# A change to a kernel

A Trainium2 kernel in raw Bass. Each change is traced through the code before it is run; then its result is given, and at the end why.

## The inputs

From the reference program:

~~~python
D_MODEL = 1024
BATCH = 1
SEQ = 512
DEPTH = 1
EPS = 1e-6
D_FF = 4 * D_MODEL
M_HEADS = 4
M_DV = D_MODEL // 8
M_DQK = M_DV // 2
M_CONV = 5
M_CHUNK = 128
A_HEADS = 4
A_NOPE = D_MODEL // 8
A_ROPE = D_MODEL // 16
A_DV = D_MODEL // 8
A_DH = A_NOPE + A_ROPE
Q_LORA = D_MODEL // 4
KV_LORA = D_MODEL // 8
ROPE_THETA = 10000.0
Q_BLOCK = 128
M_QK_W = M_HEADS * M_DQK
M_V_W = M_HEADS * M_DV
N_GATES = 4 * M_HEADS
D_MIX = M_HEADS * M_DV + A_HEADS * A_DV
IN_WIDTHS = (M_QK_W, M_QK_W, M_V_W, M_V_W, N_GATES, Q_LORA, KV_LORA, A_ROPE)
D_IN = M_QK_W * 2 + M_V_W * 2 + N_GATES + Q_LORA + KV_LORA + A_ROPE
MIX_WIDTH = D_MODEL
RET_HEADS = 4
RET_DK = MIX_WIDTH // (2 * RET_HEADS)
RET_DV = MIX_WIDTH // (2 * RET_HEADS)
RET_WIDTH = RET_HEADS * RET_DV
RET_CHUNK = 128
DIFF_HEADS = 4
DIFF_DQK = MIX_WIDTH // (4 * DIFF_HEADS)
DIFF_DV = 2 * DIFF_DQK
DIFF_WIDTH = DIFF_HEADS * DIFF_DV
IN_COLS = sum(IN_SPLITS)
IN_OFFSETS = [int(o) for o in np.cumsum(IN_SPLITS)[:-1]]
def setup_inputs(seed=0):
    out = dict(first_inputs(seed))
    for name, value in second_inputs(seed + 1).items():
        if name != "x":
            out[name + "_2"] = value
    return out
def setup_inputs(seed=0):
    import zlib
    import numpy as np
    out = dict(_drawn_inputs(seed))
    spreads = {}
    factors = {'g_mix_norm': 3.108,
     'conv_b': 23.535,
     'g_mlstm_out': 4.918,
     'g_cq': 8.0,
     'g_ckv': 8.0,
     'g_q': 8.0,
     'g_k': 8.0,
     'norm_mix_g_2': 3.096,
     'diff_subln_g_2': 34.26,
     'norm_ffn_g_2': 22.719,
     'final_norm_g_2': 7.124,
     'g_ffn_norm': 3.625}
    for name, (base, spread) in spreads.items():
        noise = np.random.default_rng([zlib.crc32(name.encode()), seed]).standard_normal(out[name].shape)
        drawn = base * np.exp(spread * noise) if base else spread * noise
        out[name] = __import__('jax').numpy.asarray(drawn.astype(out[name].dtype))
    for name, factor in factors.items():
        out[name] = (out[name] * factor).astype(out[name].dtype)
    return out
~~~

## The kernel

This version passes the check below. Parts that the changes do not touch are left out, as marked.

~~~python
from contextlib import ExitStack
import numpy as np
import concourse.bass as bass
from concourse import mybir
F32 = mybir.dt.float32
BF16 = mybir.dt.bfloat16
U32 = mybir.dt.uint32
I32 = mybir.dt.int32
ALU = mybir.AluOpType
ACT = mybir.ActivationFunctionType
AX = mybir.AxisListType
P = 128
T = 512
NT = T // P
D = 1024
KD = D // P
EPS = 1e-6
H = 4
DQK = 64
# ... lines 20 to 22 left out
A_NOPE, A_ROPE = 128, 64
# ... lines 24 to 32 left out
P_HEADS = 8
TOPK = 16
N_KEYS = 128
LAMBDA_INIT = 0.2
CW = 512
FF_GROUPS = D_FF // CW
EX_GROUPS = N_KEYS // 4
RING = 4
CONSTS = {}
def constant_table():
# ... lines 43 to 59 left out
    at, cols = 0, []
# ... lines 61 to 65 left out
    return np.concatenate(cols, axis=1)
TABLE = constant_table()
# ... lines 68 to 74 left out
class Steps:
    def __init__(self, eng, sem):
        self.eng, self.sem, self.n = eng, sem, 0
    def did(self, instruction):
        instruction.then_inc(self.sem, 1)
        self.n += 1
    def wait(self):
        self.eng.wait_ge(self.sem, self.n)
def build(nc, ins, out):
    ctx = ExitStack()
    with ctx:
        def sbuf(name, shape, dt=F32):
            return ctx.enter_context(nc.sbuf_tensor(name, shape, dt))
        def sem(name):
            return ctx.enter_context(nc.semaphore(name))
        x_sb = sbuf("x_sb", [P, NT, D])
        consts = sbuf("consts", [P, TABLE.shape[1]])
        ring = sbuf("ring", [P, RING, 4096])
# ... lines 93 to 100 stand in the diff
            at, n = CONSTS[name]
            a = consts[:, at:at + n]
# ... lines 103 to 108 left out
        def part(base, at, *shape, dt=F32):
            n = 1
            for s in shape:
                n *= s
            words = n if dt is not BF16 else n // 2
            a = base[:, at:at + words]
            if dt is not F32:
                a = a.bitcast(dt)
            if len(shape) > 1:
                names = "abcd"[:len(shape)]
                a = a.rearrange("p (%s) -> p %s" % (" ".join(names), " ".join(names)),
                                **dict(zip(names, shape)))
            return a
# ... lines 122 to 236 left out
        HT = 16
# ... lines 238 to 242 left out
        TB = 32
        gate_block = [part(split_words, 0, P, TB), part(split_words, 4096, P, TB)]
        SELECTED, GATED, EARLY, PRE = 25, 16, 11, 12
        pre_rows = part(arena, 18432, 2, D)
        u_words = u_split[:, :, :].rearrange("p h n -> p (h n)")
        pre_split = u_words[:, 0:4 * D].rearrange("p (b h n) -> p b h n", b=2, h=2)
        pre_turned = u_words[:, 4 * D:8 * D].rearrange("p (b h k e) -> p b h k e", b=2, h=2, k=KD)
        gelu_pre = part(consts, 2 * P, 3, T)
# ... lines 251 to 260 stand in the diff
        turned_dram = nc.dram_tensor("turned_table", (PRE, P, 8 * D), BF16, kind="Internal").ap()
        gate_dram = nc.dram_tensor("gate_matrix", (P, T // TB, N_KEYS, TB), F32, kind="Internal").ap()
        x_in = [sem(f"x_in{t}") for t in range(NT)]
        const_in, small_in, mix_in = sem("const_in"), sem("small_in"), sem("mix_in")
        ring_in = [sem(f"ring_in{i}") for i in range(RING)]
# ... lines 266 to 270 left out
        w_hi, w_lo, w_used = sem("w_hi"), sem("w_lo"), sem("w_used")
# ... lines 272 to 286 left out
        ff_a, ff_relu, ff_hi, ff_lo, ff_b, ff_add = (sem(f"ff_{n}") for n in ("a", "relu", "hi", "lo", "b", "add"))
# ... lines 288 to 296 left out
            sem("gate_in"), sem("gate_exp"), sem("picks_ready"), sem("picks_turned"), sem("picks_out"))
        hot_keys, hot_hi_done, hot_lo_done, gate_mm, gate_out = (
# ... lines 299 to 306 stand in the diff
        u_across = [sem("u_across0"), sem("u_across1")]
        gelu_stored = [sem(f"gelu_stored{j}") for j in range(3)]
# ... lines 309 to 312 left out
        S_OUT, S_FF, S_IN2, S_OUT2, S_WQ, S_EX = 0, 2, 18, 25, 27, 31
# ... lines 314 to 328 left out
        def arrived(j4, rounds):
            return 16 * rounds + 16 + (16 if j4 == 0 else 0)
        def ring_chunk(j, cols=CW):
            return ring[:, j % RING, 0:KD * cols].rearrange("p (k n) -> p k n", k=KD)
        def chunk_here(eng, j):
            eng.wait_ge(ring_in[j % RING], 16 if j < RING else arrived(j % RING, j // RING))
        def high(s2, k):
            return split[:, s2, 0, :].rearrange("p (k n) -> p k n", k=k)
        def low(s2, k):
            return split[:, s2, 1, :].rearrange("p (k n) -> p k n", k=k)
        def pre_place(g):
            return g % RING, 9 + g // RING
        def u_place(g):
            return 2 + g % 2, (g + 12) // 2
        def v_place(s):
            return s % 2, 12 + s // 2
        def down_group(s):
            return s if s >= 2 * EARLY else (s // 2, EARLY + s // 2)[s % 2]
        def turned_pre(g):
            return ring[:, g % RING, :].bitcast(BF16).rearrange("p (j h k e) -> p h j k e", j=4, h=2, k=KD)
        def up_bank(m):
# ... lines 350 to 358 stand in the diff
        def turn_bank(stage, k):
            return (0, 1, 2, 3, 0, 1, 6, 7)[k] if stage == "mix2" else (0, 1, 4, 5)[k % 4]
        def gate_banks(k):
            return ps[:, 2 * (k % 2):2 * (k % 2) + 2, :].rearrange("p b (t n) -> p (b t) n", t=4)
        SMALLS = 26
        block = ctx.enter_context(nc.Block())
        @block.sync
        def _(sp):
            for t in range(NT):
                sp.dma_start(x_sb[:, t, :], ins["x"][0, t * P:(t + 1) * P, :]).then_inc(x_in[t], 16)
            sp.wait_ge(filled, 4)
            sp.dma_start(gains[:, G_MIX:G_MIX + KD], ins["g_mix_norm"][0].rearrange("(p k) -> p k", k=KD)).then_inc(mix_in, 16)
            sp.dma_start(consts[:, :], ins["table"]).then_inc(const_in, 16)
            w_in = ins["w_in"][0].rearrange("(p k) n -> p k n", k=KD)
            for p, c in enumerate(Z_ORDER):
                n = z_width(c)
                sp.dma_start(ring_chunk(p, n), w_in[:, :, c * CW:c * CW + n]).then_inc(ring_in[p], 16)
# ... lines 376 to 471 left out
            def load_u(g):
                load_rows(peer_u, g, u_place(g)[0])
            def load_v(s):
                load_rows(peer_v, down_group(s), v_place(s)[0])
# ... lines 476 to 479 left out
            def load_gates(s):
                sp.dma_start(gates[:, s % 2, :, :, :], gate_dram[:, :, bass.ds(down_group(s) * 4, 4), :]).then_inc(gates_in[s % 2], 16)
            def load_gelu(g):
                for j in range(3):
                    sp.wait_ge(gelu_stored[j], 16 * ((4 * (g + 1) - j + 2) // 3))
                sp.dma_start(gelu_back, gelu_dram[:, g, :, :]).then_inc(gelu_in, 16)
# ... lines 486 to 489 left out
            def turn_rows(half):
                for h in range(2):
                    sp.dma_start_transpose(turned_u[:, h, 2 * half:2 * half + 2, :, :].rearrange("p j k e -> p (j k) e"),
                                           u_split[:, h, half * 2 * D:(half + 1) * 2 * D]).then_inc(u_across[half], 16)
# ... lines 494 to 504 left out
            for g in range(RING, 10):
                sp.wait_ge(ex_a, 4 * (g - RING) + 4)
                load_turned(g)
            for n in range(16):
                store_gates(n)
                if n in (3, 7):
                    g = 10 + n // 4
                    sp.wait_ge(ex_a, 4 * (g - RING) + 4)
                    load_turned(g)
                if n == 11:
                    sp.wait_ge(ex_a, 4 * 9)
# ... lines 516 to 521 left out
            sp.wait_ge(ex_a, 4 * 10)
            load_v(1)
            sp.wait_ge(ex_a, 4 * 11)
            load_u(12)
# ... lines 526 to 566 stand in the diff
                sp.wait_ge(out_ready, t + 1)
                sp.dma_start(out[0, t * P:(t + 1) * P, :], out_rows[:, t, :]).then_inc(out_stored, 16)
            sp.wait_ge(out_stored, 16 * NT)
        @block.gpsimd
        def _(pool):
# ... lines 572 to 609 left out
            for q in range(4):
                cols = slice(q * 1024, (q + 1) * 1024)
# ... lines 612 to 641 left out
            def split_low_quarters(s):
                pool.wait_ge(w_hi, s + 1)
                for q in range(4):
                    cols = slice(q * 1024, (q + 1) * 1024)
                    low_done = pool.tensor_tensor(split[:, s % 2, 1, cols], ring[:, (s + 5) % RING, cols], split[:, s % 2, 0, cols], ALU.subtract)
# ... lines 647 to 684 left out
            def sums(t):
                if t >= 2:
                    pool.wait_ge(picks_top, 2 * t - 2)
                four = [P, P_HEADS, TOPK, TOPK]
                pool.tensor_tensor(cand[:, t % 2, :, :, :], top_v[:, t, 0::2, :].unsqueeze(3).to_broadcast(four),
                                   top_v[:, t, 1::2, :].unsqueeze(2).to_broadcast(four), ALU.add).then_inc(cands, 1)
# ... lines 691 to 717 stand in the diff
        def _(act):
            own = Steps(act, own_a)
            squares = Steps(act, ssq_done)
            def sum_squares(src, spare, column):
# ... lines 722 to 728 left out
            for k in range(KD):
                act.wait_ge(turned, k + 1)
                act.activation(hT[:, k, :], bank(k % 2), ACT.Copy, scale=gains[:, G_MIX + k:G_MIX + k + 1]).then_inc(turned_hi, 1)
# ... lines 732 to 772 left out
            for i, b in enumerate((0, 1, 4)):
                act.wait_ge(turned, TURN["latent"] + i + 1)
                dst, gain = (cqT[:, i, :], G_CQ + i) if i < 2 else (ckvT, G_CKV)
# ... lines 776 to 944 left out
            def early_gelu(m):
# ... lines 946 to 950 left out
                act.dma_start(gelu_dram[:, m // 4, m % 4, :], gelu_pre[:, m % 3, :]).then_inc(gelu_stored[m % 3], 16)
            def gate_step(n):
# ... lines 953 to 956 left out
                act.activation(gate_block[n // 4 % 2][:, :, at:at + HB].rearrange("p n t -> p t n"),
                               gate_banks(n), ACT.Copy).then_inc(gate_out, 1)
# ... lines 959 to 969 left out
            def u_high(g, slot, rounds):
                act.wait_ge(ring_in[slot], arrived(slot, rounds))
                if not isinstance(g, int) or g > EARLY + 1:
# ... lines 973 to 1039 stand in the diff
            def turn(n, dst_bank, src):
                for t in range(NT):
                    mm = pe.transpose(bank(dst_bank)[:, t * P:(t + 1) * P], src(t), ident)
# ... lines 1043 to 1245 left out
            def three_pass(dst, hi, lo, w_hi_, w_lo_, steps, turning=None, low_pass=None):
                terms = [(a, b, k) for a, b in ((hi, w_hi_), (hi, w_lo_), (lo, w_hi_)) for k in range(steps)]
                for n, (a, b, k) in enumerate(terms):
                    if turning is not None and n < steps:
                        pe.wait_ge(turned_hi, TURN[turning] + k + 1)
                    if turning is not None and n // steps == low_pass:
                        pe.wait_ge(turned_lo, TURN_LO[turning] + k + 1)
                    mm = pe.matmul(dst, a(k), b(k), start=n == 0, stop=n == len(terms) - 1)
                return mm
# ... lines 1255 to 1382 left out
            def ret_value(h):
# ... lines 1384 to 1388 left out
                for c in range(NC):
                    dst = bank(5)[:, c * P:(c + 1) * P]
# ... lines 1391 to 1436 left out
            def half_query(n):
# ... lines 1438 to 1441 left out
                wh, wl = high(s % 2, KD), low(s % 2, KD)
# ... lines 1443 to 1468 left out
            def up_begins(g, j):
                if isinstance(g, int) and g < PRE:
                    if j == 0:
                        slot, rounds = pre_place(g)
# ... lines 1473 to 1480 stand in the diff
                for n, (a, b) in enumerate(terms):
                    mm = pe.matmul(up_bank(j), a, b, start=n == 0, stop=n == len(terms) - 1)
                mm.then_inc(ex_a, 1)
            def expert_up(g):
                for j in range(4):
                    up_tile(g, j)
            def gate_step(n):
# ... lines 1488 to 1490 left out
                for t in range(HB):
                    h, a, b = HB * n // HT % HOTS, (HB * n % HT + t) // 2, t % 2
                    dst = gate_banks(n)[:, t, :]
# ... lines 1494 to 1507 left out
            for m in range(SELECTED, SELECTED + GATED):
                up_begins(m // 4, m % 4)
                terms = up_terms(m // 4, m % 4)
                for q in range(4):
                    gate_step(4 * (m - SELECTED) + q)
                    for n in range(6 * q, 6 * q + 6):
                        mm = pe.matmul(up_bank(m), *terms[n], start=n == 0, stop=n == len(terms) - 1)
# ... lines 1515 to 1545 stand in the diff
            dve.wait_ge(rstd_done, 1)
            for t in range(NT):
                dve.tensor_scalar(xn1[:, t, :], x_sb[:, t, :], rstd[:, t:t + 1], None, ALU.mult).then_inc(xn_done, 1)
# ... lines 1549 to 1620 left out
            def running_max():
                own.wait()
                for i in range(NC):
# ... lines 1624 to 1630 left out
                    if i < NC - 1:
                        for d in range(2):
                            c = i if d == 0 else NC - 1 - i
                            last = c * P + (P - 1 if d == 0 else 0)
# ... lines 1635 to 2026 left out
            four = [P, P_HEADS, TOPK, TOPK]
# ... lines 2028 to 2056 left out
            dve.tensor_tensor(gateT[:, 1, :], bank(2), gateT[:, 0, :], ALU.subtract).then_inc(picks_out, 1)
            dve.wait_ge(picks_out, 3)
            four = [P, HT // 2, P, 2]
            numbers = iota2.unsqueeze(1).to_broadcast(four)
            for k in range(T // HT):
# ... lines 2062 to 2065 left out
                    dve.tensor_tensor(hot_2[:, h, :, :, :], numbers, by_token(keyT[:, 1, :]), ALU.is_equal).then_inc(hot_keys, 1)
                    dve.tensor_tensor(hot_1[:, h, :, :, :], numbers, by_token(keyT[:, 0, :]), ALU.is_equal).then_inc(hot_keys, 1)
                    dve.wait_ge(hot_keys, 2 * k + 1)
# ... lines 2069 to 2117 stand in the diff
                dve.scalar_tensor_tensor(out_rows[:, t, :], x_sb[:, t, :], rstd[:, t:t + 1], out_gain, ALU.mult, ALU.mult).then_inc(out_ready, 1)
            for t in range(NT):
                add_one(31, 2 * t)
                add_one(31, 2 * t + 1)
# ... lines 2122 to 2140 left out
~~~

## The check

Each version is built for the chip and then run in the instruction-level simulator with its race detector on. The run must end, and the outputs must be finite and agree with the reference within bounds. A version can fail by a data race, a semaphore race, a deadlock, NaN or inf, wrong values, a read of memory that it has not written, or a refusal by the build. The simulator fills memory that was never written with NaN and refuses most reads of bytes that still belong to an earlier tile.

## Change 1, to the kernel above

~~~diff
--- before.py
+++ after.py
@@ -93,8 +93,8 @@
         split = sbuf("split", [P, 2, 2, 4096], BF16)
         arena = sbuf("arena", [P, 20480])
         gains = sbuf("gains", [P, 64])
-        small = sbuf("small", [P, 640])
-        bcast = sbuf("bcast", [P, 656])
+        small = sbuf("small", [P, 624])
+        bcast = sbuf("bcast", [P, 1024])
         u_split = sbuf("u_split", [P, 2, 4096], BF16)
         ps = ctx.enter_context(nc.psum_tensor("ps", [P, 8, 512], F32))
         def const(name, **dims):
@@ -251,10 +251,18 @@
         gelu_back = part(arena, 8192, 4, T)
         gates = part(arena, 16384, 2, T // TB, 4, TB)
         turned_u = part(arena, 0, 2, 4, KD, P, dt=BF16)
-        gelu = part(arena, 10240, 2, T)
-        act_g = part(arena, 11264, 2, T)
-        ex_hi = part(arena, 12288, 2, 4, T, dt=BF16)
-        ex_lo = part(arena, 14336, 2, 4, T, dt=BF16)
+        whole_hi = part(arena, 10240, 4, T, dt=BF16)
+        whole_lo = part(arena, 11264, 4, T, dt=BF16)
+        part_hi = [part(arena, at, 7, 2, T // 2, dt=BF16) for at in (8192, 12288)]
+        part_lo = [part(arena, at + 1792, 7, 2, T // 2, dt=BF16) for at in (8192, 12288)]
+        even_copy = [part(arena, 11776, 2, T // 2), part(arena, 8192, 2, T // 2)]
+        last_hi = part(arena, 12288, 4, T, dt=BF16)
+        last_lo = part(arena, 13312, 4, T, dt=BF16)
+        sums_1 = [consts[:, 0:512], consts[:, 512:1024]]
+        sums_5 = [consts[:, 1024:1536], consts[:, 1536:2048]]
+        sums_6 = [bcast[:, 0:512], bcast[:, 512:1024]]
+        sums_7 = [small[:, 112:624], arena[:, 15872:16384]]
+        split_flat = split[:, :, :, :].rearrange("p s h n -> p (s h n)")
         out_gain = part(arena, 0, D)
         out_rows = part(arena, 4096, NT, D)
         gelu_dram = nc.dram_tensor("early_activations", (P, EARLY, 4, T), F32, kind="Internal").ap()
@@ -299,8 +307,10 @@
             sem("hot_keys"), sem("hot_hi_done"), sem("hot_lo_done"), sem("gate_mm"), sem("gate_out"))
         gate_stored = [sem("gate_stored0"), sem("gate_stored1")]
         gates_in = [sem("gates_in0"), sem("gates_in1")]
-        ex_a, ex_gelu, ex_mul, ex_hi_done, ex_lo_done, ex_b, ex_add = (
-            sem(n) for n in ("ex_a", "ex_gelu", "ex_mul", "ex_hi_done", "ex_lo_done", "ex_b", "ex_add"))
+        ex_a, ex_gelu, ex_mul, ex_b, ex_add = (sem(n) for n in ("ex_a", "ex_gelu", "ex_mul", "ex_b", "ex_add"))
+        whole_hi_done, whole_lo_done = sem("whole_hi_done"), sem("whole_lo_done")
+        part_hi_done, part_step, part_lo_done = sem("part_hi_done"), sem("part_step"), sem("part_lo_done")
+        v_hi, v_sums, v_lo = sem("v_hi"), sem("v_sums"), sem("v_lo")
         pre_hi, pre_lo = sem("pre_hi"), sem("pre_lo")
         pre_in, pre_across, pre_stored = ([sem(f"pre_{n}{b}") for b in range(2)] for n in ("in", "across", "stored"))
         u_split_hi, u_split_lo = sem("u_split_hi"), sem("u_split_lo")
@@ -350,9 +360,23 @@
             return bank((6, 7, 4, 5)[m % 4])
         def down_bank(b):
             return bank(b % 4)
-        def group_summed(eng, g):
-            if not isinstance(g, int) or g >= 2:
-                eng.wait_ge(ex_b, 8 * g - 7)
+        def outputs(s):
+            if not isinstance(s, int):
+                return 14 * s - 66
+            return 22 * (s // 2) + 8 * (s % 2) if s <= 2 * EARLY else 14 * s - 66
+        def down_summed(eng, s):
+            eng.wait_ge(ex_b, outputs(s + 1) + 1)
+        def product_summed(eng, s, i):
+            eng.wait_ge(ex_b, outputs(s) + (2 * i + 3))
+        def v_block(slot, e, c):
+            return ring[:, slot, :].rearrange("p (b e d) -> p e b d", b=2, e=2)[:, e, :, c * 512:(c + 1) * 512]
+        def part_place(i, h):
+            return split_flat[:, i * 2048 + h * 1024:i * 2048 + (h + 1) * 1024].rearrange("p (b d) -> p b d", b=2)
+        def half_place(c, h):
+            at = 8192 + c * 4096 + h * 2048
+            return split_flat[:, at:at + 2048].rearrange("p (j d) -> p j d", j=4)
+        def pair_banks(p):
+            return ps[:, (6, 4)[p]:(6, 4)[p] + 2, :].rearrange("p b (h t) -> p b h t", h=2)
         def z_place(n):
             p, r = divmod(n, 4)
             return (conv_in[:, r, 2:T + 2], v1[:, r, :], o1[:, r, :], tail[:, r, :])[Z_ORDER[p]]
@@ -526,41 +550,40 @@
             for i in range(EARLY):
                 g = EARLY + i
                 sp.wait_ge(ex_mul, 4 * (2 * i) + 4)
-                if i + 1 < EARLY:
-                    load_gelu(i + 1)
                 load_gates(2 * i + 2)
-                sp.wait_ge(w_lo, S_EX + 2 * i + 1)
+                sp.wait_ge(w_lo, S_EX + 2 * i + 2)
                 load_v(2 * i + 2)
                 if i == 0:
-                    sp.wait_ge(w_lo, S_EX + 2)
-                    load_v(3)
                     sp.wait_ge(ex_a, 4 * g + 4)
                     load_u(13)
-                    sp.wait_ge(ex_mul, 8)
-                    load_gates(3)
                 sp.wait_ge(u_split_lo, i + 1)
                 load_u(g + 3)
                 for half in range(2):
                     if i >= 1:
                         sp.wait_ge(ex_a, 4 * g + (2 * half + 2))
                     turn_rows(half)
-                if i >= 1:
-                    sp.wait_ge(w_lo, S_EX + 2 * i + 2)
+                sp.wait_ge(ex_mul, 4 * (2 * i + 1) + 4)
+                load_gates(2 * i + 3)
+                if i < EARLY - 1:
+                    sp.wait_ge(part_lo_done, 2 * i + 2)
+                    load_gelu(i + 1)
+                    sp.wait_ge(v_lo, 7 * i + 7)
                     load_v(2 * i + 3)
-                    sp.wait_ge(ex_mul, 4 * (2 * i + 1) + 4)
-                    load_gates(2 * i + 3)
-            for g in range(2 * EARLY, EX_GROUPS - 1):
-                sp.wait_ge(u_split_lo, g + 1 - EARLY)
-                if g + 3 < EX_GROUPS:
-                    load_u(g + 3)
-                for half in range(2):
-                    sp.wait_ge(ex_a, 4 * g + (2 * half + 2))
-                    turn_rows(half)
+            for g in range(2 * EARLY, EX_GROUPS):
+                if g < EX_GROUPS - 1:
+                    sp.wait_ge(u_split_lo, g + 1 - EARLY)
+                    if g + 3 < EX_GROUPS:
+                        load_u(g + 3)
+                    sp.wait_ge(ex_a, 4 * g + 2)
+                    turn_rows(0)
+                if g + 1 < EX_GROUPS:
+                    sp.wait_ge(v_lo, 7 * (g - 1 - EARLY))
+                    load_v(g + 1)
+                    sp.wait_ge(ex_a, 4 * g + 4)
+                    turn_rows(1)
                 if g + 2 < EX_GROUPS:
                     sp.wait_ge(ex_mul, 4 * g + 4)
                     load_gates(g + 2)
-                    sp.wait_ge(w_lo, g + (S_EX + 1))
-                    load_v(g + 2)
             sp.wait_ge(ex_a, 4 * EX_GROUPS)
             sp.dma_start(out_gain, ins["final_norm_g_2"].unsqueeze(0).to_broadcast([P, D])).then_inc(out_gain_in, 16)
             for t in range(NT):
@@ -691,27 +714,65 @@
             pool.wait_ge(key_tops, 2 * P_HEADS)
             for t in range(NT):
                 sums(t)
-            def v_low(s, slot, s2):
-                pool.wait_ge(w_hi, s + (S_EX + 1))
-                pool.tensor_tensor(split[:, s2, 1, :], ring[:, slot, :], split[:, s2, 0, :], ALU.subtract).then_inc(w_lo, 1)
+            def half_lows(i):
+                for c in range(2):
+                    pool.wait_ge(w_hi, S_EX + 2 * i + c + 1)
+                    for e in range(2):
+                        low_done = pool.tensor_tensor(half_place(c, 1)[:, e::2, :], v_block(0, e, c), half_place(c, 0)[:, e::2, :], ALU.subtract)
+                    low_done.then_inc(w_lo, 1)
             def u_low(g, slot):
                 pool.wait_ge(u_split_hi, g - EARLY)
-                pool.tensor_tensor(u_split[:, 1, :], ring[:, slot, :], u_split[:, 0, :], ALU.subtract).then_inc(u_split_lo, 1)
-            v_low(0, 0, 1)
-            v_low(1, 1, 0)
-            u_low(EARLY + 1, u_place(EARLY + 1)[0])
-            for i in range(1, EARLY):
-                v_low(2 * i, 0, 1)
+                for q in range(4):
+                    cols = slice(q * 1024, (q + 1) * 1024)
+                    low_done = pool.tensor_tensor(u_split[:, 1, cols], ring[:, slot, cols], u_split[:, 0, cols], ALU.subtract)
+                low_done.then_inc(u_split_lo, 1)
+            def block_low(l, n, i, block):
+                pool.wait_ge(v_hi, 7 * l + (n + 1))
+                pool.tensor_tensor(part_place(i, 1), block, part_place(i, 0), ALU.subtract).then_inc(v_lo, 1)
+            def first_blocks(l, slot):
+                b11, b12, b21, b22 = (v_block(slot, e, c) for e in range(2) for c in range(2))
+                block_low(l, 0, 0, b11)
+                pool.wait_ge(v_lo, 7 * l + 1)
+                pool.tensor_tensor(b11, b12, b11, ALU.subtract).then_inc(v_sums, 1)
+                block_low(l, 1, 2, b21)
+                pool.wait_ge(v_sums, 4 * l + 1)
+                pool.tensor_tensor(b12, b22, b12, ALU.subtract).then_inc(v_sums, 1)
+                block_low(l, 2, 1, b11)
+                pool.wait_ge(v_sums, 4 * l + 2)
+                block_low(l, 3, 3, b12)
+            def last_blocks(l, slot):
+                b11, b12, b21, b22 = (v_block(slot, e, c) for e in range(2) for c in range(2))
+                pool.wait_ge(v_hi, 7 * l + 3)
+                pool.wait_ge(v_lo, 7 * l + 3)
+                pool.tensor_tensor(b11, b22, b11, ALU.subtract).then_inc(v_sums, 1)
+                block_low(l, 4, 4, b22)
+                pool.wait_ge(v_sums, 4 * l + 3)
+                pool.tensor_tensor(b21, b11, b21, ALU.subtract).then_inc(v_sums, 1)
+                block_low(l, 5, 5, b11)
+                pool.wait_ge(v_sums, 4 * l + 4)
+                block_low(l, 6, 6, b21)
+            half_lows(0)
+            for i in range(EARLY):
+                first_blocks(i, 1)
+                if i >= 1:
+                    half_lows(i)
                 u_low(EARLY + 1 + i, u_place(EARLY + 1 + i)[0])
-                v_low(2 * i + 1, 1, 0)
+                last_blocks(i, 1)
+            u_low(23, 3)
+            first_blocks(11, 0)
             with pool.Fori(0, 4) as i:
-                u_low(2 * i + 23, 3)
-                v_low(2 * i + 22, 0, 1)
                 u_low(2 * i + 24, 2)
-                v_low(2 * i + 23, 1, 0)
-            u_low(31, 3)
-            v_low(30, 0, 1)
-            v_low(31, 1, 0)
+                last_blocks(2 * i + 11, 0)
+                first_blocks(2 * i + 12, 1)
+                u_low(2 * i + 25, 3)
+                last_blocks(2 * i + 12, 1)
+                first_blocks(2 * i + 13, 0)
+            last_blocks(19, 0)
+            pool.wait_ge(w_hi, S_EX + 2 * EARLY + 1)
+            for q in range(4):
+                cols = slice(q * 1024, (q + 1) * 1024)
+                low_done = pool.tensor_tensor(u_split[:, 1, cols], ring[:, 1, cols], u_split[:, 0, cols], ALU.subtract)
+            low_done.then_inc(w_lo, 1)
             for t in range(NT):
                 inverse_rms(1, D, 73 + t, t)
         @block.scalar
@@ -973,67 +1034,131 @@
                     for half in range(2):
                         act.wait_ge(u_across[half], 32 * g - 32 * (EARLY + 1))
                 act.activation(u_split[:, 0, :], ring[:, slot, :], ACT.Copy).then_inc(u_split_hi, 1)
-            def live_tiles(g, s, last):
-                group_summed(act, s)
-                for j in range(4):
-                    act.wait_ge(ex_a, 4 * g + (j + 1))
-                    if j >= 2:
-                        act.wait_ge(ex_mul, 4 * s + (j - 1))
-                    elif last is not None:
-                        act.wait_ge(ex_mul, 4 * last + (j + 3))
-                    act.activation(gelu[:, j % 2, :], up_bank(j), ACT.Gelu).then_inc(ex_gelu, 1)
-                    act.wait_ge(ex_mul, 4 * s + (j + 1))
-                    act.activation(ex_hi[:, s % 2, j, :], act_g[:, j % 2, :], ACT.Copy).then_inc(ex_hi_done, 1)
-            def steady_tiles(g, par):
-                group_summed(act, g)
-                for j in range(4):
-                    act.wait_ge(ex_a, 4 * g + (j + 1))
-                    act.wait_ge(ex_mul, 4 * g + max(j - 1, 0))
-                    act.activation(gelu[:, j % 2, :], up_bank(j), ACT.Gelu).then_inc(ex_gelu, 1)
-                    act.wait_ge(ex_mul, 4 * g + (j + 1))
-                    act.activation(ex_hi[:, par, j, :], act_g[:, j % 2, :], ACT.Copy).then_inc(ex_hi_done, 1)
-            def v_high(s, slot, rounds, s2):
+            def half_highs(i):
+                slot, rounds = v_place(2 * i)
                 act.wait_ge(ring_in[slot], arrived(slot, rounds))
-                group_summed(act, s)
-                act.activation(split[:, s2, 0, :], ring[:, slot, :], ACT.Copy).then_inc(w_hi, 1)
-            def stored_tiles(s):
-                group_summed(act, s)
-                for j in range(4):
-                    act.wait_ge(ex_mul, 4 * s + j + 1)
-                    act.activation(ex_hi[:, s % 2, j, :], act_g[:, j % 2, :], ACT.Copy).then_inc(ex_hi_done, 1)
+                for c in range(2):
+                    if i >= 1:
+                        product_summed(act, 2 * i - 1, 5 + c)
+                    src = ring[:, slot, :].rearrange("p (j d) -> p j d", j=4)[:, :, c * 512:(c + 1) * 512]
+                    act.activation(half_place(c, 0), src, ACT.Copy).then_inc(w_hi, 1)
+            def block_high(i, block):
+                act.activation(part_place(i, 0), block, ACT.Copy).then_inc(v_hi, 1)
+            def first_blocks(l, slot, rounds, past, between=None):
+                b11, b12, b21, b22 = (v_block(slot, e, c) for e in range(2) for c in range(2))
+                act.wait_ge(ring_in[slot], arrived(slot, rounds))
+                if past is not None:
+                    product_summed(act, past, 0)
+                block_high(0, b11)
+                if between is not None:
+                    between()
+                if past is not None:
+                    product_summed(act, past, 2)
+                block_high(2, b21)
+                act.wait_ge(v_sums, 4 * l + 1)
+                block_high(1, b11)
+                if past is not None:
+                    product_summed(act, past, 3)
+                act.wait_ge(v_sums, 4 * l + 2)
+                block_high(3, b12)
+            def fifth_sixth(l, slot, past):
+                b11, b12, b21, b22 = (v_block(slot, e, c) for e in range(2) for c in range(2))
+                if past is None:
+                    act.wait_ge(ex_b, outputs(2 * l) + 5)
+                else:
+                    product_summed(act, past, 5)
+                block_high(4, b22)
+                act.wait_ge(v_sums, 4 * l + 3)
+                block_high(5, b11)
+            def seventh(l, slot, past):
+                if past is None:
+                    down_summed(act, 2 * l)
+                else:
+                    down_summed(act, past)
+                act.wait_ge(v_sums, 4 * l + 4)
+                block_high(6, v_block(slot, 1, 0))
+            def live_gelu(g, j):
+                act.wait_ge(ex_a, 4 * g + (j + 1))
+                act.activation(up_bank(j), up_bank(j), ACT.Gelu).then_inc(ex_gelu, 1)
+            def part_high(s, l, buf, p, copy):
+                act.wait_ge(ex_mul, 4 * s + (2 * p + 2))
+                four = pair_banks(p)
+                act.activation(part_hi[buf][:, 0:2, p, :], four[:, :, 0, :], ACT.Copy)
+                act.activation(part_hi[buf][:, 2, p, :], four[:, 1, 1, :], ACT.Copy)
+                act.activation(even_copy[copy], four[:, 0, :, :], ACT.Copy).then_inc(part_hi_done, 1)
+            def part_sums_high(l, buf, p):
+                act.wait_ge(part_step, 8 * l + (4 * p + 4))
+                act.activation(part_hi[buf][:, 3:7, p, :].rearrange("p (b h) t -> p b h t", b=2), pair_banks(p), ACT.Copy).then_inc(part_hi_done, 1)
+            def stored_tile(i, j):
+                act.wait_ge(ex_mul, 8 * i + j + 1)
+                act.activation(whole_hi[:, j, :], gelu_back[:, j, :], ACT.Copy).then_inc(whole_hi_done, 1)
             early_gelu(SELECTED + GATED)
             for q in range(2):
                 act.wait_ge(gate_stored[q], 16 * 8)
             for b in range(2):
                 act.wait_ge(pre_stored[b], 32 * PRE)
-            v_high(0, *v_place(0), 1)
+            half_highs(0)
             for m in range(SELECTED + GATED + 1, 4 * EARLY):
                 early_gelu(m)
             for i in range(EARLY):
-                stored_tiles(2 * i)
-                if i == 0:
-                    v_high(1, *v_place(1), 0)
-                    live_tiles(EARLY, 1, None)
-                    u_high(EARLY + 1, *u_place(EARLY + 1))
-                else:
-                    v_high(2 * i, *v_place(2 * i), 1)
-                    u_high(EARLY + 1 + i, *u_place(EARLY + 1 + i))
-                    v_high(2 * i + 1, *v_place(2 * i + 1), 0)
-                    live_tiles(EARLY + i, 2 * i + 1, 2 * i - 1)
+                g, s = EARLY + i, 2 * i + 1
+                if i >= 1:
+                    down_summed(act, s - 3)
+                for j in range(4):
+                    stored_tile(i, j)
+                first_blocks(i, *v_place(s), s - 2 if i >= 1 else None)
+                if i >= 1:
+                    half_highs(i)
+                live_gelu(g, 0)
+                u_high(g + 1, *u_place(g + 1))
+                live_gelu(g, 1)
+                if i >= 1:
+                    down_summed(act, s - 2)
+                part_high(s, i, 1, 0, 1)
+                part_sums_high(i, 1, 0)
+                live_gelu(g, 2)
+                live_gelu(g, 3)
+                part_high(s, i, 1, 1, 1)
+                part_sums_high(i, 1, 1)
+                fifth_sixth(i, 1, None)
+                seventh(i, 1, None)
+            def live_step(g, l, buf, slot, rounds, block_six, u_next):
+                if u_next is not None:
+                    u_high(*u_next)
+                live_gelu(g, 0)
+                if block_six:
+                    fifth_sixth(l - 1, 1 - slot, g - 2)
+                live_gelu(g, 1)
+                if block_six:
+                    seventh(l - 1, 1 - slot, g - 2)
+                down_summed(act, g - 2)
+                part_high(g, l, buf, 0, 0)
+                part_sums_high(l, buf, 0)
+                live_gelu(g, 2)
+                live_gelu(g, 3)
+                part_high(g, l, buf, 1, 0)
+                first_blocks(l, slot, rounds, g - 1, lambda: part_sums_high(l, buf, 1))
+            live_step(22, 11, 0, 0, v_place(22)[1], False, (23, *u_place(23)))
             with act.Fori(0, 4) as i:
-                u_high(2 * i + 23, 3, i + 17)
-                steady_tiles(2 * i + 22, 0)
-                v_high(2 * i + 22, 0, i + 23, 1)
-                u_high(2 * i + 24, 2, i + 18)
-                steady_tiles(2 * i + 23, 1)
-                v_high(2 * i + 23, 1, i + 23, 0)
-            u_high(31, *u_place(31))
-            steady_tiles(30, 0)
-            v_high(30, *v_place(30), 1)
-            steady_tiles(31, 1)
-            v_high(31, *v_place(31), 0)
+                live_step(2 * i + 23, 2 * i + 12, 1, 1, i + 23, True, (2 * i + 24, 2, i + 18))
+                live_step(2 * i + 24, 2 * i + 13, 0, 0, i + 24, True, (2 * i + 25, 3, i + 18))
+            live_gelu(31, 0)
+            fifth_sixth(19, 0, 29)
+            live_gelu(31, 1)
+            seventh(19, 0, 29)
+            down_summed(act, 29)
+            for j in range(4):
+                if j >= 2:
+                    live_gelu(31, j)
+                act.wait_ge(ex_mul, 4 * 31 + j + 1)
+                act.activation(last_hi[:, j, :], up_bank(j), ACT.Copy).then_inc(whole_hi_done, 1)
+            slot, rounds = v_place(31)
+            act.wait_ge(ring_in[slot], arrived(slot, rounds))
+            for half in range(2):
+                act.wait_ge(u_across[half], 32 * (EX_GROUPS - EARLY - 1))
+            act.activation(u_split[:, 0, :], ring[:, slot, :], ACT.Copy).then_inc(w_hi, 1)
             for t in range(NT):
-                act.wait_ge(ex_add, 8 * (EX_GROUPS - 1) + 2 * t + 6)
+                act.wait_ge(ex_add, outputs(EX_GROUPS - 1) + 2 * t + 6)
                 sum_squares(x_sb[:, t, :], ps[:, 6:8, :].rearrange("p a b -> p (a b)"), t)
         @block.tensor
         def _(pe):
@@ -1473,8 +1598,11 @@
                         pe.wait_ge(ring_in[slot], arrived(slot, rounds))
                 elif j % 2 == 0:
                     pe.wait_ge(u_across[j // 2], 32 * g - 32 * (PRE - 1))
-                if not isinstance(g, int) or 4 * g + j >= 4:
-                    pe.wait_ge(ex_gelu, 4 * g + (j - 3))
+                if isinstance(g, int) and g <= EARLY:
+                    if 4 * g + j >= 4:
+                        pe.wait_ge(ex_gelu, 4 * g + (j - 3))
+                else:
+                    pe.wait_ge(part_lo_done, 2 * (g - EARLY) + (j // 2 - 1))
             def up_tile(g, j):
                 up_begins(g, j)
                 terms = up_terms(g, j)
@@ -1515,31 +1643,57 @@
                 mm.then_inc(ex_a, 1)
             for m in range(SELECTED + GATED, 4 * EARLY):
                 up_tile(m // 4, m % 4)
-            def expert_down(s, par, s2):
-                pe.wait_ge(w_hi, s + (S_EX + 1))
-                pe.wait_ge(w_lo, s + (S_EX + 1))
-                pe.wait_ge(ex_lo_done, 4 * s + 4)
-                wh, wl = high(s2, 4), low(s2, 4)
-                for b in range(8):
-                    t, c = divmod(b, 2)
+            def down_bank_free(s, n):
+                pe.wait_ge(ex_add, outputs(s) + (n + 1))
+            def whole_down(i):
+                s = 2 * i
+                pe.wait_ge(whole_lo_done, 4 * i + 4)
+                for n in range(8):
+                    c, t = divmod(n, 4)
+                    if t == 0:
+                        pe.wait_ge(w_lo, S_EX + 2 * i + c + 1)
+                    rows_ = slice(t * P, (t + 1) * P)
+                    down_bank_free(s, n)
+                    three_pass(down_bank(outputs(s) + n), lambda j: whole_hi[:, j, rows_], lambda j: whole_lo[:, j, rows_],
+                               lambda j: half_place(c, 0)[:, j, :], lambda j: half_place(c, 1)[:, j, :], 4).then_inc(ex_b, 1)
+            def seven_down(s, l, buf, first_bank):
+                pe.wait_ge(part_lo_done, 2 * l + 2)
+                for i, q in enumerate((0, 6, 1, 4, 5, 3, 2)):
+                    pe.wait_ge(v_lo, 7 * l + (1, 3, 3, 4, 5, 6, 7)[i])
+                    for r in range(2):
+                        rows_ = slice(r * P, (r + 1) * P)
+                        down_bank_free(s, 2 * i + r)
+                        three_pass(down_bank(first_bank + 2 * i + r), lambda j: part_hi[buf][:, q, j, rows_], lambda j: part_lo[buf][:, q, j, rows_],
+                                   lambda j: part_place(i, 0)[:, j, :], lambda j: part_place(i, 1)[:, j, :], 2).then_inc(ex_b, 1)
+            def last_down():
+                s = EX_GROUPS - 1
+                pe.wait_ge(whole_lo_done, 4 * EARLY + 4)
+                pe.wait_ge(w_lo, S_EX + 2 * EARLY + 1)
+                wh, wl = (u_split[:, h, :].rearrange("p (j d) -> p j d", j=4) for h in range(2))
+                for n in range(8):
+                    t, c = divmod(n, 2)
                     rows_, cols = slice(t * P, (t + 1) * P), slice(c * 512, (c + 1) * 512)
-                    pe.wait_ge(ex_add, 8 * s + (b + 1))
-                    three_pass(down_bank(b), lambda j: ex_hi[:, par, j, rows_], lambda j: ex_lo[:, par, j, rows_],
+                    down_bank_free(s, n)
+                    three_pass(down_bank(outputs(s) + n), lambda j: last_hi[:, j, rows_], lambda j: last_lo[:, j, rows_],
                                lambda j: wh[:, j, cols], lambda j: wl[:, j, cols], 4).then_inc(ex_b, 1)
             pe.sem_inc(ex_b, 1)
             for i in range(EARLY):
                 expert_up(EARLY + i)
                 if i == 0:
                     pe.wait_ge(gate_out, 16 * NT + 2)
-                expert_down(2 * i, 0, 1)
+                whole_down(i)
                 if i < EARLY - 1:
-                    expert_down(2 * i + 1, 1, 0)
-            with pe.Fori(0, 5) as i:
-                expert_up(2 * i + 22)
-                expert_down(2 * i + 21, 1, 0)
+                    seven_down(2 * i + 1, i, 1, outputs(2 * i + 1))
+            expert_up(22)
+            seven_down(21, 10, 1, outputs(21))
+            with pe.Fori(0, 4) as i:
                 expert_up(2 * i + 23)
-                expert_down(2 * i + 22, 0, 1)
-            expert_down(31, 1, 0)
+                seven_down(2 * i + 22, 2 * i + 11, 0, 2)
+                expert_up(2 * i + 24)
+                seven_down(2 * i + 23, 2 * i + 12, 1, 0)
+            expert_up(31)
+            seven_down(30, 19, 0, outputs(30))
+            last_down()
         @block.vector
         def _(dve):
             own = Steps(dve, own_v)
@@ -2069,49 +2223,119 @@
                     dve.tensor_tensor(hot_lo[:, h, :, :, :], hot_2[:, h, :, :, :], by_token(gateT[:, 1, :]), ALU.mult).then_inc(hot_lo_done, 1)
                     dve.tensor_tensor(hot_hi[:, h, :, :, :], hot_2[:, h, :, :, :], by_token(gateT[:, 0, :]), ALU.mult).then_inc(hot_hi_done, 1)
             def gate_times(activations, par, j):
-                dve.tensor_tensor(act_g[:, j % 2, :].rearrange("p (b t) -> p b t", t=TB), activations.rearrange("p (b t) -> p b t", t=TB),
-                                  gates[:, par, :, j, :], ALU.mult).then_inc(ex_mul, 1)
-            def low_part(s, par, j):
-                dve.wait_ge(ex_mul, 4 * s + (j + 1))
-                dve.wait_ge(ex_hi_done, 4 * s + (j + 1))
-                dve.tensor_tensor(ex_lo[:, par, j, :], act_g[:, j % 2, :], ex_hi[:, par, j, :], ALU.subtract).then_inc(ex_lo_done, 1)
-            def live_hidden(g, s, par, gate_loads):
-                dve.wait_ge(gates_in[par], gate_loads)
-                group_summed(dve, s)
-                for j in range(4):
-                    dve.wait_ge(ex_gelu, 4 * g + (j + 1))
-                    gate_times(gelu[:, j % 2, :], par, j)
-                    low_part(s, par, j)
-            def add_one(s, b):
-                t, c = divmod(b, 2)
-                dve.wait_ge(ex_b, 8 * s + (b + 2))
+                tiled = activations.rearrange("p (b t) -> p b t", t=TB)
+                dve.tensor_tensor(tiled, tiled, gates[:, par, :, j, :], ALU.mult).then_inc(ex_mul, 1)
+            def add_whole(s, n):
+                c, t = divmod(n, 4)
+                dve.wait_ge(ex_b, outputs(s) + n + 2)
                 dst = x_sb[:, t, c * 512:(c + 1) * 512]
-                dve.tensor_tensor(dst, down_bank(b), dst, ALU.add).then_inc(ex_add, 1)
-            def expert_add(s):
-                for b in range(8):
-                    add_one(s, b)
+                dve.tensor_tensor(dst, down_bank(outputs(s) + n), dst, ALU.add).then_inc(ex_add, 1)
+            def add_part(s, n, first_bank):
+                i, r = divmod(n, 2)
+                dve.wait_ge(ex_b, outputs(s) + (n + 2))
+                dst = (sums_1[r], sums_5[r], x_sb[:, r, 0:512], sums_7[r], x_sb[:, r, 512:1024], sums_6[r], x_sb[:, 2 + r, 0:512])[i]
+                src = down_bank(first_bank + n)
+                if isinstance(s, int) and s == 1 and i in (0, 1, 3, 5):
+                    dve.tensor_copy(dst, src).then_inc(ex_add, 1)
+                elif i == 6:
+                    dve.tensor_tensor(dst, dst, src, ALU.subtract).then_inc(ex_add, 1)
+                else:
+                    dve.tensor_tensor(dst, src, dst, ALU.add).then_inc(ex_add, 1)
             def stored_hidden(i):
                 s = 2 * i
                 dve.wait_ge(gates_in[0], 16 * (i + 1))
                 dve.wait_ge(gelu_in, 16 * (i + 1))
-                group_summed(dve, s)
+                past = [] if i == 0 else list(range(14))
                 for j in range(4):
                     gate_times(gelu_back[:, j, :], 0, j)
-                    if i >= 1:
-                        add_one(s - 1, 2 * j)
-                    low_part(s, 0, j)
-                    if i >= 1:
-                        add_one(s - 1, 2 * j + 1)
+                    for n in past[0:2]:
+                        add_part(s - 1, n, outputs(s - 1))
+                    dve.wait_ge(whole_hi_done, 4 * i + j + 1)
+                    dve.tensor_tensor(whole_lo[:, j, :], gelu_back[:, j, :], whole_hi[:, j, :], ALU.subtract).then_inc(whole_lo_done, 1)
+                    for n in past[2:4]:
+                        add_part(s - 1, n, outputs(s - 1))
+                    past = past[4:]
+            def part_gelu(s, g, par, j):
+                dve.wait_ge(ex_gelu, 4 * g + (j + 1))
+                gate_times(up_bank(j), par, j)
+            def part_lows(l, buf, p):
+                four = pair_banks(p)
+                dve.wait_ge(part_hi_done, 4 * l + (2 * p + 1))
+                dve.tensor_tensor(part_lo[buf][:, 0:2, p, :], four[:, :, 0, :], part_hi[buf][:, 0:2, p, :], ALU.subtract)
+                dve.tensor_tensor(part_lo[buf][:, 2, p, :], four[:, 1, 1, :], part_hi[buf][:, 2, p, :], ALU.subtract).then_inc(part_step, 1)
+            def part_adds(l, p, copy):
+                four = pair_banks(p)
+                a11, a21, a12, a22 = four[:, 0, 0, :], four[:, 0, 1, :], four[:, 1, 0, :], four[:, 1, 1, :]
+                c11, c21 = even_copy[copy][:, 0, :], even_copy[copy][:, 1, :]
+                dve.wait_ge(part_step, 8 * l + (4 * p + 1))
+                dve.tensor_tensor(a22, a22, c21, ALU.add)
+                dve.tensor_tensor(a21, a11, c21, ALU.subtract).then_inc(part_step, 1)
+                dve.wait_ge(part_step, 8 * l + (4 * p + 2))
+                dve.tensor_tensor(c21, a22, c11, ALU.subtract)
+                dve.tensor_tensor(a11, a22, c11, ALU.subtract).then_inc(part_step, 1)
+                dve.wait_ge(part_step, 8 * l + (4 * p + 3))
+                dve.tensor_tensor(a12, a12, c21, ALU.subtract).then_inc(part_step, 1)
+            def part_sums_lows(l, buf, p):
+                dve.wait_ge(part_hi_done, 4 * l + (2 * p + 2))
+                dve.tensor_tensor(part_lo[buf][:, 3:7, p, :].rearrange("p (b h) t -> p b h t", b=2), pair_banks(p),
+                                  part_hi[buf][:, 3:7, p, :].rearrange("p (b h) t -> p b h t", b=2), ALU.subtract).then_inc(part_lo_done, 1)
+            def live_hidden(g, s, l, buf, par, copy, gate_loads, add, count):
+                dve.wait_ge(gates_in[par], gate_loads)
+                part_gelu(s, g, par, 0)
+                part_gelu(s, g, par, 1)
+                part_lows(l, buf, 0)
+                part_adds(l, 0, copy)
+                part_sums_lows(l, buf, 0)
+                part_gelu(s, g, par, 2)
+                part_gelu(s, g, par, 3)
+                add(0)
+                part_lows(l, buf, 1)
+                add(1)
+                part_adds(l, 1, copy)
+                add(2)
+                add(3)
+                part_sums_lows(l, buf, 1)
+                for n in range(4, count):
+                    add(n)
             dve.sem_inc(ex_add, 4)
+            for j in range(3):
+                dve.wait_ge(gelu_stored[j], 16 * ((4 * EARLY - j + 2) // 3))
             for i in range(EARLY):
                 stored_hidden(i)
-                live_hidden(EARLY + i, 2 * i + 1, 1, 16 * (i + 1))
-                expert_add(2 * i)
-            with dve.Fori(0, 5) as i:
-                live_hidden(2 * i + 22, 2 * i + 22, 0, i * 16 + 192)
-                expert_add(2 * i + 21)
-                live_hidden(2 * i + 23, 2 * i + 23, 1, i * 16 + 192)
-                expert_add(2 * i + 22)
+                live_hidden(EARLY + i, 2 * i + 1, i, 1, 1, 1, 16 * (i + 1), lambda n: add_whole(2 * i, n), 8)
+            live_hidden(22, 22, 11, 0, 0, 0, 192, lambda n: add_part(21, n, outputs(21)), 14)
+            with dve.Fori(0, 4) as i:
+                live_hidden(2 * i + 23, 2 * i + 23, 2 * i + 12, 1, 1, 0, i * 16 + 192, lambda n: add_part(2 * i + 22, n, 2), 14)
+                live_hidden(2 * i + 24, 2 * i + 24, 2 * i + 13, 0, 0, 0, i * 16 + 208, lambda n: add_part(2 * i + 23, n, 0), 14)
+            dve.wait_ge(gates_in[1], 16 * 16)
+            for j in range(4):
+                part_gelu(31, 31, 1, j)
+                dve.wait_ge(whole_hi_done, 4 * EARLY + j + 1)
+                dve.tensor_tensor(last_lo[:, j, :], up_bank(j), last_hi[:, j, :], ALU.subtract).then_inc(whole_lo_done, 1)
+            for n in range(14):
+                add_part(30, n, outputs(30))
+            def add_to(dst, src):
+                own.wait()
+                own.did(dve.tensor_tensor(dst, dst, src, ALU.add))
+            def products_out(r):
+                add_to(sums_6[r], sums_1[r])
+                add_to(x_sb[:, r, 0:512], sums_1[r])
+                add_to(sums_7[r], sums_6[r])
+                add_to(x_sb[:, r, 512:1024], sums_6[r])
+                add_to(x_sb[:, 2 + r, 0:512], sums_7[r])
+                add_to(x_sb[:, 2 + r, 512:1024], sums_7[r])
+                add_to(x_sb[:, r, 512:1024], sums_5[r])
+                add_to(x_sb[:, 2 + r, 512:1024], sums_5[r])
+            def add_one(s, n):
+                t, c = divmod(n, 2)
+                if n == 0:
+                    products_out(0)
+                if n == 2:
+                    products_out(1)
+                own.wait()
+                dve.wait_ge(ex_b, outputs(s) + n + 2)
+                dst = x_sb[:, t, c * 512:(c + 1) * 512]
+                dve.tensor_tensor(dst, down_bank(outputs(s) + n), dst, ALU.add).then_inc(ex_add, 1)
             dve.wait_ge(out_gain_in, 16)
             def final_row(t):
                 dve.wait_ge(rstd_done, 24 + t)
~~~

### Trace

1. Hunks in order.
 - Buffers: `small` 640 to 624 and `bcast` 656 to 1024 columns.
 - Arena: new `whole_*`, `part_*`, `even_copy`, `last_*`. Product sums lie in `consts`, `bcast`, `small` and `arena[15872:16384]`.
 - Semaphores: `whole_*_done`, `part_*`, `v_hi`, `v_sums`, `v_lo` replace `ex_hi_done` and `ex_lo_done`.
 - Helpers: `outputs`, `v_block`, `part_place`, `half_place`, `pair_banks` (banks 6-7, 4-5).
 - Sync: the v, u, gate and gelu loads are reordered, with `load_v(g + 1)` behind a `v_lo` count.
 - Pool: `first_blocks` and `last_blocks` form sums of weight blocks inside the ring slot.
 - Act: Gelu in place in PSUM, plus high parts.
 - PE: `whole_down`, `seven_down`, `last_down`.
 - DVE: in-place gating, sums of activations, 14 adds per `seven_down` step, and a final combination.

2. Space. x_sb 16384 + ring 65536 + split 32768 + arena 81920 + gains 256 + u_split 16384 = 213248 bytes. Adding small 2496 and bcast 4096 gives 219840, against 218432 before. The width of `TABLE` is left out, so the total cannot be formed; growth is 1408 bytes.

3. Arena. `part_hi[0]` and `part_lo[0]` take 8192-11776, `even_copy[0]` 11776-12288, the buf 1 parts 12288-15872, `sums_7[1]` 15872-16384, and gates start at 16384. Does `even_copy[1]` at 8192 destroy `gelu_back`? Act writes it after `ex_mul` 4s+2 for the live step, which DVE issues after its `whole_lo` reads of the stored step. The reload waits `part_lo_done` 2i+2. Closed.

4. Algebra. `part_hi` rows 0, 1, 2 hold A11, A12, A22. `part_adds` leaves a22 = A21+A22 (row 6), a21 = A11-A21 (row 4), a11 = S2 (row 3) and a12 = A12-S2 (row 5). On Pool, b11 = B12-B11, b12 = B22-B12, later b11 = B22-T1, then b21 = T2-B21. Order `(0, 6, 1, 4, 5, 3, 2)` pairs P1, P5, P2, P7, P3, P6, P4. `products_out` forms P1+P6, adds P7, and spreads P5 and U3 correctly; P4 is subtracted. The values agree.

5. Operands. Each new DVE operation has one PSUM and one SBUF input (`a22` with `c21`, `up_bank` with `gates`). The Trainium skill's PSUM page allows only one PSUM tensor input, so this is legal. Pool touches only SBUF.

6. Output counts. `outputs(21)` = 220+8 = 228, `outputs(22)` = 242 = 14*22-66, `outputs(31)` = 368. PE waits `ex_add` >= k+1 with 4 preset, so output k-4 has been added before its bank is reused; DVE waits `ex_b` k+2 with 1 preset. In the dynamic loop the first banks are 2 (242 % 4) and 0 (256 % 4). Consistent.

7. Activation handshake, l=11. `part_hi_done` 45 precedes `part_lows`; `part_step` 89, 90, 91, 92 precede Act's sums; `part_hi_done` 46 precedes `part_sums_lows`, giving `part_lo_done` 23. PE's g=23, j=0 waits 2*12-1 = 23. Banks 6-7 are free then. Closed.

8. Weight handshake within one l. Act gives highs 0, 2, 1, 3, 4, 5, 6, and Pool's lows follow the same order. T1 overwrites b11 after `v_lo` 7l+1; T2 overwrites it after `v_hi` and `v_lo` 7l+3. PE's waits 1, 3, 3, 4, 5, 6, 7 match. Slot content is last read by block 6, so a slot is free only at `v_lo` 7l+7.

9. Reuse of slots in the early loop. `load_v(2*i + 3)` reuses slot 1 from s=2i+1, l=i, and waits `v_lo, 7 * i + 7`: exactly that. `load_v(2*i + 2)` waits `w_lo` S_EX+2i+2, both halves. Closed.

10. Reuse in the late loop: `sp.wait_ge(v_lo, 7 * (g - 1 - EARLY))` then `load_v(g + 1)`. The slot was held by s=g-1, whose l is g-1-11 = g-12, so completion is 7*(g-11). The wait is 7*(g-12). At g=22: load 23, slot 1, old s=21, l=10, completion 77, wait 70. Does something else order it? `u_split_lo` g+1-EARLY = 12 is raised by `u_low(23, 3)`, which follows `last_blocks(10, 1)` on Pool. Each core runs Pool instructions in order, so its completion covers the earlier ones, and each low waited on its high. This first trip is covered.

11. At g=23: load 24, slot 0, old s=22, l=11, completion 84, wait 77. `u_split_lo` 13 comes from `u_low(24, 2)`, the first statement of the `Fori` body; `last_blocks(2 * i + 11, 0)` with l=11 stands after it. So that cover is gone.

12. Could `sp.wait_ge(ex_a, 4 * g + 2)` = 94 order it? PE's up-tile (23,1) needs `part_lo_done` 23 and u data, nothing of l=11's last blocks. Act performs `live_gelu(23, 0)` at `ex_a` 93 and only then `fifth_sixth(11, 0, 21)`, reading b22 and b11 of slot 0. `seventh` follows `live_gelu(23, 1)`, which itself waits for `ex_a` 94. PE reaches 94 without waiting for either.

13. Other waits before that load: `ex_mul` 92 and the earlier loads concern step 22. `seven_down(22)` follows `expert_up(23)` on PE and gates nothing on sync here. The transposes of `turn_rows(0)` are issued, not waited for. The body of `load_rows` is left out; the removed code placed its `w_lo` wait outside it, and the new early loop does the same with `v_lo`.

14. So the DMA of group 24 writes `ring[:, 0, :]` while Act and Pool still have to read b22, b11 and b21 of group 22, and Pool also writes b11 and b21 there. At `ex_a` 94 Act's `seventh` cannot have finished, since it stands behind a Gelu waiting for the same count. g=24 repeats it: `u_low(25, 3)` precedes `last_blocks(12, 1)`; need 91, wait 84.

15. Remaining places. The final `load_v(31)` and `last_down` use the `u_split` buffer after `u_across` 32*20 per half, consistent. Reuse of `split` places is guarded by `product_summed` of the preceding step. `gelu_pre` in `consts` is released by DVE's `gelu_stored` waits before the sums are first written. No cycle was seen.

16. Weighing: the unresolved table width is a small risk. The `v_lo` count one group short is a missing order between a DMA write and engine accesses from g=23 on, and the conflicting accesses are close in time. Corrupted weights could also follow, but the detector meets the unordered accesses first. The forecast is a data race in ring slot 0.

Verdict before the run: it fails with a data race (chance of passing: 5 in 100).

### Result

The version failed with a data race.

~~~text
RaceCondition: Single-core race (core 0)
WRITE(ring) without proper synchronization with prior op READ(ring) which is Pool instruction #416, but this WRITE is only synchronized with Pool instructions through #412. The current op is SDMA packets on HWDGE queue of SP (qSPDynamicHW) engines 0,1,2,3,4,5,6,7,8,9,10,11,12,13,14,15 (#414 on engine 0).
Prior Instruction I-1766 :  PL TensorTensor wait:S[v_hi]>=R[Pool_tmp_1763] out=[dt.bfloat16@split_set+11264:[[16384, 128], [1, 1024]]] in=[dt.float32@ring_set:[[16384, 128], [2048, 2], [1, 512]], dt.bfloat16@split_set+10240:[[16384, 128], [1, 1024]]] op=AluOpType.subtract  update:S[v_lo]++1
Current Instruction I-873 :  SP DMACopy wait:S[v_lo]>=77 out=[dt.float32@ring_set:[[16384, 128], [1, 4096]]] in=[dt.float32@in_peer_v_2_set+98304:[[131072, 128], [1, 4096]]] queue=qSPDynamicHW mode=Copy oob_is_err=True cce_op=AluOpType.bypass single_packet=False ant_dge_precooked=True  update:S[ring_in0]+=16
~~~

## Trying a fix

Steps 10 to 14 found this. The SP write, waiting `v_lo` 77, loads group 24 (98304 = 24*4096). The prior Pool read, output `split_set+11264`, is the low of place 5, `b11`, in `last_blocks(11, 0)`. The load needs 84, which is 7 * (g - EARLY). A separate missing wait precedes `products_out`.

~~~diff
--- before.py
+++ after.py
@@ -578,5 +578,5 @@
                     turn_rows(0)
                 if g + 1 < EX_GROUPS:
-                    sp.wait_ge(v_lo, 7 * (g - 1 - EARLY))
+                    sp.wait_ge(v_lo, 7 * (g - EARLY))
                     load_v(g + 1)
                     sp.wait_ge(ex_a, 4 * g + 4)
@@ -2315,4 +2315,5 @@
             for n in range(14):
                 add_part(30, n, outputs(30))
+            dve.wait_ge(ex_add, outputs(EX_GROUPS - 1) + 4)
             def add_to(dst, src):
                 own.wait()
~~~

The seventh low is the last access of a slot, so 7 * (g - EARLY) closes every reload. It needs only up-tiles already fed, so no cycle appears. At the end, DVE's wait for product 13 covers adds 0 to 9, while `products_out(0)` reads `sums_6[0]`, written by add 10. The second edit waits for all fourteen adds plus the preset 4. Main remaining risk: a later ordering or accuracy fault that the first race hid. Chance of passing: 82 in 100.

The patched version passed the check.

The pass confirms both waits together, on no chip; neither edit ran alone. The first cures the slot race; the second adds an order that no run reported missing. "It needs only up-tiles already fed" is false: `last_blocks(11, 0)`, for one, also waits for highs that Act holds behind `product_summed` and `down_summed` of step 21. Given up: `load_v(g + 1)` beside the last blocks of group g - 1, and `products_out(0)` beside the last adds. The printed code shows no other place to mend.

## Why change 1 failed

The rule is that a DMA may refill a ring slot only after the last access of the group that leaves it. For a group split into seven blocks that is the seventh low of the group: the seventh is Pool's last read, and each low waits on `v_hi`, so Act's reads are covered too. Before the change `load_v(g + 2)` stood behind `w_lo` at `g + (S_EX + 1)`, which only the finished low of group g could supply.

On a chip the load may overwrite weights still to be split: the Trainium skill's DMA page leaves ordering to semaphores. That harm was not run.

The trace in hindsight. The forecast was right, by the real cause, found in steps 10 to 12.

Step 15 is false in "guarded by `product_summed` of the preceding step": in the late loop `seventh` guards place 6 with `down_summed`, and in the early loop `fifth_sixth` waits on `ex_b` directly. Step 5 is false in "Each new DVE operation has one PSUM and one SBUF input": `add_to`, the `whole_lo` subtraction and the rewritten `gate_times` on `gelu_back` take two SBUF inputs, and `tensor_copy` in `add_part` takes a single input; no operation takes two tensor inputs from PSUM, so its conclusion stands.

Step 15 is also false where it calls the final `load_v(31)` consistent: that load fills ring slot 1, not `u_split`. At g=30 it waits for `v_lo` 126 and needs 133, and `u_low(31)`, which raises the `u_split_lo` count it waits for, precedes `last_blocks(18, 1)` on Pool. It is the same fault, and the first edit mends it as well.

The trace also missed that `products_out` has only `own.wait()` after the `ex_add` writes of `add_part(30, n, ...)`. The patched version waits for 368+4 = 372; the failing run never reported it, so no run shows that this wait was needed.

Step 2's total rested on the left-out table width, step 13 on the left-out `load_rows`. The build went through to simulation, so space is settled.

To carry over. When a buffer-reload wait is rewritten as a count over a slot ring, compute the count of the last access to the slot being reloaded on each of the first two trips. An incidental wait may cover the first trip and not the second.
